# Synchronisation of the gated-linear-attention tail (sample state loads, per-head output norm), with debug hooks removed

A Trainium2 kernel in raw Bass, reviewed for correctness before it was run.

## The reference

~~~python
import math
import jax, jax.numpy as jnp
from jax import lax
import numpy as np
D_MODEL = 1024
BATCH = 1
SEQ = 512
DEPTH = 2
DEC_BATCH = 8
DEC_SEQ = 4
PAST_LEN = 2048
PAGE_SIZE = 128
N_META = 16
N_EVEN = (DEPTH + 1) // 2
N_ODD = DEPTH // 2
A_HEADS = 8
A_HEAD_DIM = D_MODEL // 16
A_KV_HEADS = 2
A_GROUP = A_HEADS // A_KV_HEADS
A_WIDTH = A_HEADS * A_HEAD_DIM
IDX_HEADS = 8
IDX_DIM = 64
TOPK_MAX = 256
Q_BLOCK = 128
POOL_WINDOWS = (2, 4, 8, 16)
POOL_GROUPS = 4
POOL_WIDTH = D_MODEL // 2
POOL_GROUP_DIM = POOL_WIDTH // POOL_GROUPS
POOL_BUF = 15
EVEN_SIZES = (A_WIDTH, A_KV_HEADS * A_HEAD_DIM, A_KV_HEADS * A_HEAD_DIM, IDX_HEADS * IDX_DIM, IDX_DIM, IDX_HEADS, POOL_WIDTH)
EVEN_IN = A_WIDTH + 2 * A_KV_HEADS * A_HEAD_DIM + IDX_HEADS * IDX_DIM + IDX_DIM + IDX_HEADS + POOL_WIDTH
EVEN_MIX = A_WIDTH + POOL_WIDTH
GLA_HEADS = 4
GLA_DK = D_MODEL // 2 // GLA_HEADS
GLA_DV = D_MODEL // GLA_HEADS
GLA_GATE_RANK = 16
GLA_GATE_NORM = 16.0
GLA_CHUNK = 64
ODD_SIZES = (GLA_HEADS * GLA_DK, GLA_HEADS * GLA_DK, GLA_HEADS * GLA_DV, GLA_HEADS * GLA_DV, GLA_GATE_RANK)
ODD_IN = 2 * GLA_HEADS * GLA_DK + 2 * GLA_HEADS * GLA_DV + GLA_GATE_RANK
ODD_MIX = GLA_HEADS * GLA_DV
D_FF = ((8 * D_MODEL + 3 * 256 - 1) // (3 * 256)) * 256
NORM_EPS = 1e-6
kernel_name = 'dsa_pool_gla_meta_hybrid_step'
def rmsnorm(x, g):
    xf = x.astype(jnp.float32)
    y = xf * lax.rsqrt(jnp.mean(xf * xf, axis=-1, keepdims=True) + NORM_EPS)
    return (y * g.astype(jnp.float32)).astype(x.dtype)
def split_cols(p, sizes):
    out, off = [], 0
    for s in sizes:
        out.append(p[..., off:off + s])
        off += s
    return out
def swiglu(h, wg, wu, wd):
    return (jax.nn.silu(h @ wg) * (h @ wu)) @ wd
def dsa_core(q, qi, wi, qpos, kidx, gather_kv, topk):
    B, T = q.shape[:2]
    Lk = kidx.shape[1]
    s = jnp.einsum('bthd,bsd->bths', qi.astype(jnp.float32), kidx.astype(jnp.float32))
    score = jnp.einsum('bths,bth->bts', jax.nn.relu(s), wi.astype(jnp.float32))
    vis = jnp.arange(Lk)[None, :] <= qpos[:, None]
    score = jnp.where(vis[None], score, -jnp.inf)
    _, idx = lax.top_k(score, topk)
    valid = idx <= qpos[None, :, None]
    k_sel, v_sel = gather_kv(idx)
    qg = q.reshape(B, T, A_KV_HEADS, A_GROUP, A_HEAD_DIM)
    logits = jnp.einsum('btkgd,btjkd->btkgj', qg, k_sel).astype(jnp.float32) * (A_HEAD_DIM ** -0.5)
    logits = jnp.where(valid[:, :, None, None, :], logits, -jnp.inf)
    p = jax.nn.softmax(logits, axis=-1).astype(v_sel.dtype)
    o = jnp.einsum('btkgj,btjkd->btkgd', p, v_sel)
    return o.reshape(B, T, A_WIDTH)
def rows_gather(src, idx):
    return jax.vmap(lambda sb, ib: sb[ib])(src, idx)
def dsa_prompt(q, k, v, qi, ki, wi):
    B, L = q.shape[:2]
    topk = min(TOPK_MAX, L // 4)
    nb = -(-L // Q_BLOCK)
    Lpad = nb * Q_BLOCK
    pad = lambda t: jnp.pad(t, [(0, 0), (0, Lpad - L)] + [(0, 0)] * (t.ndim - 2))
    qp, qip, wip = pad(q), pad(qi), pad(wi)
    gather = lambda idx: (rows_gather(k, idx), rows_gather(v, idx))
    def block(start):
        sl = lambda t: lax.dynamic_slice_in_dim(t, start, Q_BLOCK, axis=1)
        qpos = start + jnp.arange(Q_BLOCK)
        return dsa_core(sl(qp), sl(qip), sl(wip), qpos, ki, gather, topk)
    out = lax.map(block, jnp.arange(nb) * Q_BLOCK)
    return jnp.moveaxis(out, 0, 1).reshape(B, Lpad, A_WIDTH)[:, :L]
def dsa_sample(q, k_new, v_new, qi, ki_new, wi, pool_k, pool_v, pool_ki, page_table):
    DB, T = q.shape[:2]
    past = page_table.shape[1] * PAGE_SIZE
    topk = min(TOPK_MAX, (past + T) // 4)
    ki_past = pool_ki[page_table].reshape(DB, past, IDX_DIM)
    ki_all = jnp.concatenate([ki_past.astype(ki_new.dtype), ki_new], axis=1)
    kflat = pool_k.reshape(-1, A_KV_HEADS, A_HEAD_DIM)
    vflat = pool_v.reshape(-1, A_KV_HEADS, A_HEAD_DIM)
    def gather(idx):
        ip = jnp.minimum(idx, past - 1)
        page = jax.vmap(lambda pt, i: pt[i])(page_table, ip // PAGE_SIZE)
        phys = page * PAGE_SIZE + ip % PAGE_SIZE
        inew = jnp.clip(idx - past, 0, T - 1)
        is_new = (idx >= past)[..., None, None]
        k_sel = jnp.where(is_new, rows_gather(k_new, inew), kflat[phys].astype(k_new.dtype))
        v_sel = jnp.where(is_new, rows_gather(v_new, inew), vflat[phys].astype(v_new.dtype))
        return k_sel, v_sel
    qpos = past + jnp.arange(T)
    return dsa_core(q, qi, wi, qpos, ki_all, gather, topk)
def multiscale_pool(u, prefix, pos, w_grp, scale):
    B, T, C = u.shape
    ext = jnp.concatenate([prefix, u], axis=1)
    extf = ext.astype(jnp.float32)
    cs = jnp.pad(jnp.cumsum(extf, axis=1), ((0, 0), (1, 0), (0, 0)))
    end = cs[:, POOL_BUF + 1:]
    outs = []
    for g, w in enumerate(POOL_WINDOWS):
        sl = slice(g * POOL_GROUP_DIM, (g + 1) * POOL_GROUP_DIM)
        start = cs[:, POOL_BUF + 1 - w:POOL_BUF + 1 - w + T, sl]
        cnt = jnp.minimum(w, pos + 1).astype(jnp.float32)[None, :, None]
        outs.append((end[..., sl] - start) / cnt - extf[:, POOL_BUF:, sl])
    d = jnp.stack(outs, axis=2).astype(u.dtype)
    y = jnp.einsum('btgc,gce->btge', d, w_grp).reshape(B, T, C)
    return y * scale, ext[:, -POOL_BUF:]
def even_project(h, w_in):
    B, T, _ = h.shape
    q, k, v, qi, ki, wi, u = split_cols(h @ w_in, EVEN_SIZES)
    return (q.reshape(B, T, A_HEADS, A_HEAD_DIM), k.reshape(B, T, A_KV_HEADS, A_HEAD_DIM),
            v.reshape(B, T, A_KV_HEADS, A_HEAD_DIM), qi.reshape(B, T, IDX_HEADS, IDX_DIM), ki, wi, u)
def even_prompt(h, w_in, w_out, pw, ps):
    B, L, _ = h.shape
    q, k, v, qi, ki, wi, u = even_project(h, w_in)
    oa = dsa_prompt(q, k, v, qi, ki, wi)
    prefix = jnp.zeros((B, POOL_BUF, POOL_WIDTH), u.dtype)
    ob, buf = multiscale_pool(u, prefix, jnp.arange(L), pw, ps)
    y = jnp.concatenate([oa.astype(h.dtype), ob], axis=-1) @ w_out
    return y, k, v, ki, buf
def even_sample(h, pool_k, pool_v, pool_ki, buf0, page_table, w_in, w_out, pw, ps):
    T = h.shape[1]
    q, k, v, qi, ki, wi, u = even_project(h, w_in)
    past = page_table.shape[1] * PAGE_SIZE
    oa = dsa_sample(q, k, v, qi, ki, wi, pool_k, pool_v, pool_ki, page_table)
    ob, buf = multiscale_pool(u, buf0.astype(u.dtype), past + jnp.arange(T), pw, ps)
    y = jnp.concatenate([oa.astype(h.dtype), ob], axis=-1) @ w_out
    return y, k, v, ki, buf
def gla_scan(q, k, v, loga, S, chunk):
    B, T, H, DK = q.shape
    DV = v.shape[-1]
    n = T // chunk
    to_chunks = lambda t: jnp.moveaxis(t.astype(jnp.float32).reshape(B, n, chunk, H, t.shape[-1]), 1, 0)
    causal = jnp.tril(jnp.ones((chunk, chunk), bool))[None, :, :, None, None]
    def step(S, xs):
        qc, kc, vc, gc = xs
        b = jnp.cumsum(gc, axis=1)
        o_inter = jnp.einsum('bthd,bhde->bthe', qc * jnp.exp(b), S)
        diff = b[:, :, None] - b[:, None, :]
        decay = jnp.exp(jnp.where(causal, diff, -jnp.inf))
        att = jnp.einsum('bthd,bshd,btshd->bths', qc, kc, decay)
        o_intra = jnp.einsum('bths,bshe->bthe', att, vc)
        bl = b[:, -1]
        S = jnp.exp(bl)[..., None] * S + jnp.einsum('bshd,bshe->bhde', kc * jnp.exp(bl[:, None] - b), vc)
        return S, o_inter + o_intra
    S, o = lax.scan(step, S.astype(jnp.float32), (to_chunks(q), to_chunks(k), to_chunks(v), to_chunks(loga)))
    return jnp.moveaxis(o, 0, 1).reshape(B, T, H, DV), S
def gla_project(h, w_in, wgu, bg):
    B, T, _ = h.shape
    q, k, v, g, gd = split_cols(h @ w_in, ODD_SIZES)
    q = q.reshape(B, T, GLA_HEADS, GLA_DK) * (GLA_DK ** -0.5)
    k = k.reshape(B, T, GLA_HEADS, GLA_DK)
    v = v.reshape(B, T, GLA_HEADS, GLA_DV)
    loga = jax.nn.log_sigmoid((gd @ wgu + bg).astype(jnp.float32)) / GLA_GATE_NORM
    return q, k, v, g, loga.reshape(B, T, GLA_HEADS, GLA_DK)
def gla_output(o, g, gn, w_out, dtype):
    B, T = o.shape[:2]
    on = rmsnorm(o, gn).astype(dtype)
    on = on * jax.nn.silu(g.reshape(B, T, GLA_HEADS, GLA_DV))
    return on.reshape(B, T, ODD_MIX) @ w_out
def odd_prompt(h, w_in, wgu, bg, gn, w_out):
    B, L, _ = h.shape
    q, k, v, g, la = gla_project(h, w_in, wgu, bg)
    S0 = jnp.zeros((B, GLA_HEADS, GLA_DK, GLA_DV), jnp.float32)
    head = lambda t: t[:, :N_META]
    tail = lambda t: t[:, N_META:]
    o_m, S = gla_scan(head(q), head(k), head(v), head(la), S0, N_META)
    o_r, S = gla_scan(tail(q), tail(k), tail(v), tail(la), S, math.gcd(GLA_CHUNK, L - N_META))
    o = jnp.concatenate([o_m, o_r], axis=1)
    return gla_output(o, g, gn, w_out, h.dtype), S.astype(h.dtype)
def odd_sample(h, S0, w_in, wgu, bg, gn, w_out):
    T = h.shape[1]
    q, k, v, g, la = gla_project(h, w_in, wgu, bg)
    o, S = gla_scan(q, k, v, la, S0, math.gcd(GLA_CHUNK, T))
    return gla_output(o, g, gn, w_out, h.dtype), S.astype(h.dtype)
def setup_inputs(seed: int = 0) -> dict:
    key = jax.random.key(seed)
    ks = jax.random.split(key, 26)
    nrm = lambda k, shape, s: jax.random.normal(k, shape, jnp.float32) * s
    n_pages = PAST_LEN // PAGE_SIZE
    n_used = DEC_BATCH * n_pages
    n_pool = n_used + max(1, n_used // 4)
    page_table = jax.random.permutation(ks[0], n_pool)[:n_used].reshape(DEC_BATCH, n_pages).astype(jnp.int32)
    out_s = (2 * DEPTH) ** -0.5
    return {
        'x_prompt': nrm(ks[1], (BATCH, SEQ, D_MODEL), 1.0),
        'x_sample': nrm(ks[2], (DEC_BATCH, DEC_SEQ, D_MODEL), 1.0),
        'cache_k': nrm(ks[3], (N_EVEN, n_pool, PAGE_SIZE, A_KV_HEADS, A_HEAD_DIM), 1.0),
        'cache_v': nrm(ks[4], (N_EVEN, n_pool, PAGE_SIZE, A_KV_HEADS, A_HEAD_DIM), 1.0),
        'cache_kidx': nrm(ks[5], (N_EVEN, n_pool, PAGE_SIZE, IDX_DIM), 1.0),
        'state_pool': nrm(ks[6], (N_EVEN, DEC_BATCH, POOL_BUF, POOL_WIDTH), 1.0),
        'state_gla': nrm(ks[7], (N_ODD, DEC_BATCH, GLA_HEADS, GLA_DK, GLA_DV), 1.0),
        'page_table': page_table,
        'meta_tokens': nrm(ks[8], (N_META, D_MODEL), 1.0),
        'norm_mix': 1.0 + nrm(ks[9], (DEPTH, D_MODEL), 0.05),
        'norm_ffn': 1.0 + nrm(ks[10], (DEPTH, D_MODEL), 0.05),
        'norm_final': 1.0 + nrm(ks[11], (D_MODEL,), 0.05),
        'w_in_even': nrm(ks[12], (N_EVEN, D_MODEL, EVEN_IN), D_MODEL ** -0.5),
        'w_out_even': nrm(ks[13], (N_EVEN, EVEN_MIX, D_MODEL), EVEN_MIX ** -0.5 * out_s),
        'pool_w': nrm(ks[14], (N_EVEN, POOL_GROUPS, POOL_GROUP_DIM, POOL_GROUP_DIM), POOL_GROUP_DIM ** -0.5),
        'pool_scale': 1.0 + nrm(ks[15], (N_EVEN, POOL_WIDTH), 0.1),
        'w_in_odd': nrm(ks[16], (N_ODD, D_MODEL, ODD_IN), D_MODEL ** -0.5),
        'gla_w_gate_up': nrm(ks[17], (N_ODD, GLA_GATE_RANK, GLA_HEADS * GLA_DK), GLA_GATE_RANK ** -0.5),
        'gla_b_gate': nrm(ks[18], (N_ODD, GLA_HEADS * GLA_DK), 0.1),
        'gla_norm': 1.0 + nrm(ks[19], (N_ODD, GLA_DV), 0.05),
        'w_out_odd': nrm(ks[20], (N_ODD, ODD_MIX, D_MODEL), ODD_MIX ** -0.5 * out_s),
        'ffn_w_gate': nrm(ks[21], (DEPTH, D_MODEL, D_FF), D_MODEL ** -0.5),
        'ffn_w_up': nrm(ks[22], (DEPTH, D_MODEL, D_FF), D_MODEL ** -0.5),
        'ffn_w_down': nrm(ks[23], (DEPTH, D_FF, D_MODEL), D_FF ** -0.5 * out_s),
    }
def reference(x_prompt, x_sample, cache_k, cache_v, cache_kidx, state_pool, state_gla, page_table,
              meta_tokens, norm_mix, norm_ffn, norm_final, w_in_even, w_out_even, pool_w, pool_scale,
              w_in_odd, gla_w_gate_up, gla_b_gate, gla_norm, w_out_odd, ffn_w_gate, ffn_w_up, ffn_w_down):
    B = x_prompt.shape[0]
    meta = jnp.broadcast_to(meta_tokens.astype(x_prompt.dtype)[None], (B, N_META, D_MODEL))
    xp = jnp.concatenate([meta, x_prompt], axis=1)
    xs = x_sample
    kp_l, vp_l, kip_l, bp_l, ks_l, vs_l, kis_l, bs_l, Sp_l, Ss_l = [], [], [], [], [], [], [], [], [], []
    for l in range(DEPTH):
        hp = rmsnorm(xp, norm_mix[l])
        hs = rmsnorm(xs, norm_mix[l])
        if l % 2 == 0:
            e = l // 2
            yp, kp, vp, kip, bp = even_prompt(hp, w_in_even[e], w_out_even[e], pool_w[e], pool_scale[e])
            ys, kss, vss, kis, bs = even_sample(hs, cache_k[e], cache_v[e], cache_kidx[e], state_pool[e], page_table,
                                                w_in_even[e], w_out_even[e], pool_w[e], pool_scale[e])
            kp_l.append(kp); vp_l.append(vp); kip_l.append(kip); bp_l.append(bp)
            ks_l.append(kss); vs_l.append(vss); kis_l.append(kis); bs_l.append(bs)
        else:
            o = l // 2
            yp, Sp = odd_prompt(hp, w_in_odd[o], gla_w_gate_up[o], gla_b_gate[o], gla_norm[o], w_out_odd[o])
            ys, Ss = odd_sample(hs, state_gla[o], w_in_odd[o], gla_w_gate_up[o], gla_b_gate[o], gla_norm[o], w_out_odd[o])
            Sp_l.append(Sp); Ss_l.append(Ss)
        xp = xp + yp
        xs = xs + ys
        xp = xp + swiglu(rmsnorm(xp, norm_ffn[l]), ffn_w_gate[l], ffn_w_up[l], ffn_w_down[l])
        xs = xs + swiglu(rmsnorm(xs, norm_ffn[l]), ffn_w_gate[l], ffn_w_up[l], ffn_w_down[l])
    y_prompt = rmsnorm(xp, norm_final)[:, N_META:]
    y_sample = rmsnorm(xs, norm_final)
    return (y_prompt, y_sample,
            jnp.stack(kp_l), jnp.stack(vp_l), jnp.stack(kip_l),
            jnp.stack(ks_l), jnp.stack(vs_l), jnp.stack(kis_l),
            jnp.stack(bp_l), jnp.stack(bs_l),
            jnp.stack(Sp_l), jnp.stack(Ss_l))
_drawn_inputs = setup_inputs
def setup_inputs(seed=0):
    import zlib
    import numpy as np
    out = dict(_drawn_inputs(seed))
    spreads = {}
    factors = {'gla_norm': 4.21}
    for name, (base, spread) in spreads.items():
        noise = np.random.default_rng([zlib.crc32(name.encode()), seed]).standard_normal(out[name].shape)
        drawn = base * np.exp(spread * noise) if base else spread * noise
        out[name] = __import__('jax').numpy.asarray(drawn.astype(out[name].dtype))
    for name, factor in factors.items():
        out[name] = (out[name] * factor).astype(out[name].dtype)
    return out
~~~

## The kernel before

This version deadlocked:

~~~text
DeadlockException: Deadlock detected!
simulate(): machine quiescent with 8 timeline(s) still parked — deadlock:
  core 0 I-1149: parked on SemWait { wait: SyncWait { sync_type: semaphore, id: 207, ant_name: Some("lev_q"), wait_mode: sem_ge_imm, wait_value: Some(14), wait_reg: None }, receive_overhead_ns: 0 }
  core 0 I-1636: parked on SemWait { wait: SyncWait { sync_type: semaphore, id: 108, ant_name: Some("hi_done"), wait_mode: sem_ge_reg, wait_value: None, wait_reg: Some("Pool_tmp_1633") }, receive_overhead_ns: 35 }
  core 0 I-1637: parked on DeviceAcquire { device: Engine { engine: Pool, component: WAIT_STAGE }, role: OTHER, parts: DeviceParts { mask: 65535, mode: 0 } }
  core 0 I-2858: parked on SemWait { wait: SyncWait { sync_type: semaphore, id: 232, ant_name: Some("oi_ev"), wait_mode: sem_ge_imm, wait_value: Some(1), wait_reg: None }, receive_overhead_ns: 8 }
  core 0 I-2860: parked on DeviceAcquire { device: Engine { engine: Activation, component: WAIT_STAGE }, role: OTHER, parts: DeviceParts { mask: 65535, mode: 0 } }
  core 0 I-2862: parked on DeviceAcquire { device: Engine { engine: Activation, component: WAIT_STAGE }, role: OTHER, parts: DeviceParts { mask: 65535, mode: 0 } }
  core 0 I-4793: parked on SemWait { wait: SyncWait { sync_type: semaphore, id: 230, ant_name: Some("su_done"), wait_mode: sem_ge_imm, wait_value: Some(1), wait_reg: None }, receive_overhead_ns: 11 }
[cut]
~~~

Parts that the change does not touch are left out, as marked.

~~~python
from contextlib import ExitStack
import concourse.bass as bass
from concourse import mybir
ALU = mybir.AluOpType
ACT = mybir.ActivationFunctionType
F32 = mybir.dt.float32
F32R = mybir.dt.float32r
BF16 = mybir.dt.bfloat16
I32 = mybir.dt.int32
AX = mybir.AxisListType
ds = bass.ds
P = 128
D = 1024
KC = D // P
META = 16
SEQ = 512
LP = META + SEQ
DB, DT = 8, 4
NS = DB * DT
R = LP + NS
HALF = R // 2
RB = 112
NRB = R // RB
LAST = LP - (NRB - 1) * RB
EPS = 1e-6
HD = 64
NH, NKV, GRP = 8, 2, 4
IH = 8
PAST, PAGE = 2048, 128
NPG = PAST // PAGE
SKEYS = PAST + NS
TOPK_P = min(256, LP // 4)
TOPK_S = min(256, (PAST + DT) // 4)
PADS = -TOPK_P % 8
ROUNDS_P = (TOPK_P + PADS) // 8
ROUNDS_S = TOPK_S // 8
PAD_SCORE, HIDDEN, TAKEN, TAKEN_CUT = 3.0e38, -1.0e38, -3.3e38, -3.2e38
NEG = -1.0e30
SCALE = HD ** -0.5
PB = 15
EXT = PB + LP
SEG = PB + DT
UEW = EXT + DB * SEG
FF = 2816
FT = FF // P
F_A, F_B = 12, 10
GH, GDK, GDV = 4, 128, 256
LEAD = 48
CH = 64
GW = LEAD + R
NCH = 10
GWP = NCH * CH
LEVELS = (64, 32, 16, 8, 4, 2)
GNORM = 16.0
C_ID, C_ONE, C_A8, C_DM, C_EX, C_VN, C_FN, C_INV = 0, 128, 256, 384, 448, 704, 736, 768
C_EPS = 832
C_A = 834
G_ONE, G_MASK, G_RST, G_SB = 0, 128, 128 + 7 * 64, 128 + 7 * 64 + GWP
C_G = G_SB + DB
EVEN_SLABS = [(768, 256), (1024, 256), (512, 256), (1280, 72), (0, 256), (256, 256), (1352, 256), (1608, 256)]
EVEN_TILES = [2, 2, 2, 1, 2, 2, 2, 2]
# ... lines 62 to 68 left out
class Gemm:
    def __init__(self, kind, slab0, use0, use1, iters, kcs=(KC, KC), **more):
        self.kind, self.slab0, self.use0, self.use1, self.iters, self.kcs = kind, slab0, use0, use1, iters, kcs
        self.done0 = use0 - (1 if use0 <= use1 + 1 else 2)
        self.slabs = 2 * iters
        self.more = more
def plan():
    out = {}
    s, u0, u1 = len(EVEN_SLABS), 8, 7
    def add(name, kind, iters, kcs=(KC, KC), uses=2, **more):
        nonlocal s, u0, u1
        g = Gemm(kind, s, u0, u1, iters, kcs, **more)
        out[name] = g
        s += 2 * iters
        u0 += uses * iters
        u1 += uses * iters
    def ffn(l):
        add(f"up{l}a", "up", 6, layer=l, f0=0)
        add(f"down{l}a", "down", 4, (6, 6), 1, layer=l, k0=0)
        add(f"up{l}b", "up", 5, layer=l, f0=F_A)
        add(f"down{l}b", "down", 4, (5, 5), 1, layer=l, k0=F_A)
    add("out0", "out", 2, layer=0)
    ffn(0)
    out["gd"] = Gemm("gd", s, u0, u1, 0)
    s += 1
    u0 += 1
    add("oq", "odd", 1, c0=0)
    add("okv", "odd", 3, c0=512)
    add("og", "odd", 2, c0=2048)
    add("out1", "out", 2, layer=1)
    ffn(1)
    return out, s
def trunk(nc, t, o, debug=None):
    gemms, n_slabs = plan()
    norm_cols = {"mix0": 0, "mix1": 8, "ffn0": 16, "ffn1": 24, "final": 32}
    COL_PS, COL_BG, COL_GN = 40, 44, 48
    with ExitStack() as ctx:
        def sem(name):
            return ctx.enter_context(nc.semaphore(name))
        def sb(name, shape, dt):
            return ctx.enter_context(nc.sbuf_tensor(name, shape, dt))
        XT = sb("XT", [P, KC, R], F32)
        HHI = sb("HHI", [P, KC, R], F32R)
        HLO = sb("HLO", [P, KC, R], F32R)
        RAW = sb("RAW", [P, 2, KC, 256], F32)
        WHI = sb("WHI", [P, 2, KC, 256], F32R)
        WLO = sb("WLO", [P, 2, KC, 256], F32R)
        CA = sb("CA", [P, C_A], F32)
        COLS = sb("COLS", [P, 50], F32)
        IDB = sb("IDB", [P, P], BF16)
        EXB = sb("EXB", [NS, 2, P], BF16)
        NRM = sb("NRM", [P, 6, R], F32)
        base = nc.sbuf_base
        SQ, HT, RT, RR = NRM[:, 0:2, :], NRM[:, 2:4, :], NRM[:, 4, :], NRM[:, 5, :]
        PS = ctx.enter_context(nc.psum_tensor("PS", [P, 8, 512], F32))
        top = [0]
        def region(name, shape, dt, at=None):
            size = {F32: 4, F32R: 4, BF16: 2, I32: 4}[dt]
            n = size
# ... lines 128 to 136 left out
        XROW, _, _ = region("XROW", [RB, NRB, D], F32, z_at)
        KN, _, _ = region("KN", [P, 2, NPG, P], F32, z_at)
        KTS, _, _ = region("KTS", [P, PAST], F32, kit_at)
        SR, sr_at, _ = region("SR", [P, SKEYS], F32)
        PA, _, _ = region("PA", [P, 2, UEW], F32, sr_at)
        PD, _, _ = region("PD", [P, R], F32, sr_at + (2 * UEW * 4 + 31) // 32 * 32)
# ... lines 143 to 145 left out
        SS, _, _ = region("SS", [NS, SKEYS], F32)
        NMS, _, _ = region("NMS", [NS, SKEYS], BF16)
        QT, _, _ = region("QT", [P, 4, R], F32)
        KT, _, _ = region("KT", [P, R], F32)
        KX, _, _ = region("KX", [P, R], F32)
        VT, _, _ = region("VT", [P, R], F32)
        KID, _, _ = region("KID", [P, R], F32)
        WIT, _, _ = region("WIT", [8, R], F32)
        KVR, _, _ = region("KVR", [RB, 6, 320], F32)
# ... lines 155 to 157 left out
        NM, _, _ = region("NM", [RB, NRB, LP], BF16)
        QIS, _, _ = region("QIS", [P, DB, IH, DT], F32)
        WSEL, _, _ = region("WSEL", [P, 2, NS], F32)
        WIR, _, _ = region("WIR", [RB, NRB, IH], F32)
        M8, _, _ = region("M8", [RB, 4, 8], F32)
        M8S, _, _ = region("M8S", [NS, 8], F32)
        ST, _, _ = region("ST", [RB, 3, NRB * NH], F32)
        STS, _, _ = region("STS", [P, 8], F32)
        VEC, _, _ = region("VEC", [50, P], F32)
        SPN, _, _ = region("SPN", [DB * PB, 512], F32)
        PW, _, _ = region("PW", [P, 4, P], F32)
        PTB, _, _ = region("PTB", [1, DB * NPG], I32)
        QBD, _, _ = region("QBD", [P, DB, 2, GRP * DT], F32)
        UN, _, _ = region("UN", [P, 4, NS], F32)
        even_top = top[0]
        RL = nc.alloc_sbuf_tensor_at("RL", [RB, 2, LP], F32, offset=base - 6 * R * 4)
        PR = nc.alloc_sbuf_tensor_at("PR", [RB, 2, LP], F32, offset=base - 6 * R * 4)
        PT = nc.alloc_sbuf_tensor_at("PT", [RB, 2, NRB, RB], F32, offset=base - 6 * R * 4 + 2 * LP * 4)
        UO = nc.alloc_sbuf_tensor_at("UO", [NS, 2, 512], F32, offset=base - 6 * R * 4 + 2 * LP * 4 + 2 * NRB * RB * 4)
        top[0] = 0
        AHI, _, _ = region("AHI", [P, F_A, R], F32R)
        ALO, _, _ = region("ALO", [P, F_A, R], F32R)
        SG, _, _ = region("SG", [P, 2, R], F32)
        AT, _, _ = region("AT", [P, 2, R], F32)
        ffn_top = top[0]
        CG, _, _ = region("CG", [P, C_G], F32)
        WGU, _, _ = region("WGU", [16, GH * GDK], F32)
        GD, _, _ = region("GD", [16, R], F32)
        BC, _, odd_a = region("BC", [P, GH, GW], F32)
        top[0] = 0
        G, _, _ = region("G", [P, 16, GW], F32)
        ATT, _, _ = region("ATT", [P, 2, GW], F32)
        STATE, _, _ = region("STATE", [P, 2, GH, GDV], F32)
        LK, _, _ = region("LK", [P, 2, 2, GW], F32)
        assert top[0] <= ffn_top
        top[0] = odd_a
        EB, _, _ = region("EB", [P, GH, NCH - 1 + DB], F32)
        VR, _, _ = region("VR", [P, 2, 2 * GDV], F32)
        KR, _, _ = region("KR", [P, 2, 2 * GDK], F32)
        KB, shared, _ = region("KB", [96, 2, 2 * GDK], F32)
        shared = top[0]
        LQ, _, _ = region("LQ", [P, 2, 2, GW], F32)
        odd_top = top[0]
        top[0] = shared
        SIN, _, _ = region("SIN", [P, 2, GH, GDV], F32)
        SNEW, _, _ = region("SNEW", [P, 2, GH, GDV], F32)
        odd_top = max(odd_top, top[0])
        LE = NRM[:, :, :].rearrange("p a n -> p (a n)")[:, 0:4 * GW].rearrange("p (s h n) -> p s h n", s=2, h=2)
        GSC = NRM[:, 0:2, :]
        GRR = NRM[:, 2:6, :]
        YR, _, _ = region("YR", [RB, 4, 512], F32, 0)
        print("SBUF: base", base, "even", even_top, "ffn", ffn_top, "odd", odd_top, "end", base + max(even_top, ffn_top, odd_top), "avail", nc.sbuf_bytes_remaining)
        IDN = CA[:, C_ID:C_ID + P]
        ONE = CA[:, C_ONE:C_ONE + P]
        acc = [PS[:, 0:2, :], PS[:, 2:4, :]]
        def halves(a, n=P):
            return acc[a][0:n, :, 0:HALF]
        def halved(ap):
            return ap.rearrange("p (a n) -> p a n", a=2)
        in_consts, in_vecs, in_x, in_pt, in_spn, in_pw = (sem(n) for n in ("in_consts", "in_vecs", "in_x", "in_pt", "in_spn", "in_pw"))
        raw_in = [sem("raw_in0"), sem("raw_in1")]
        hi_done, lo_done, slab_used = sem("hi_done"), sem("lo_done"), sem("slab_used")
        acc_done, acc_free = sem("acc_done"), [sem("acc_free0"), sem("acc_free1")]
        vec_tr, cols_ready, x_tr, xe_d, xe_a = (sem(n) for n in ("vec_tr", "cols_ready", "x_tr", "xe_d", "xe_a"))
        sq_ready, sq_used, rt_ready, rr_ready, ht_ready, hhi_ready, h_ready = (
            sem(n) for n in ("sq_ready", "sq_used", "rt_ready", "rr_ready", "ht_ready", "hhi_ready", "h_ready"))
        casts = sem("casts")
        wi_tr, wir_ready, wsel_ready, qis_ready = (sem(n) for n in ("wi_tr", "wir_ready", "wsel_ready", "qis_ready"))
        il_ready, relu_done, sc_done, sc_masked, pads_set = (sem(n) for n in ("il_ready", "relu_done", "sc_done", "sc_masked", "pads_set"))
        kidx_in = [sem(f"kidx_in{i}") for i in range(4)]
        kit_tr, kit_ready, ss_done, sr_done, comb_done, comb_evac = (
            sem(n) for n in ("kit_tr", "kit_ready", "ss_done", "sr_done", "comb_done", "comb_evac"))
        tk, nm_ready, nm_final, tks, nms_ready, newscore = (sem(n) for n in ("tk", "nm_ready", "nm_final", "tks", "nms_ready", "newscore"))
# ... lines 231 to 253 left out
        NCP = NCH - 1
        WP = NCP * CH
        block = ctx.enter_context(nc.Block())
        a0, n_a = {}, 0
        for g in gemms.values():
            a0[g] = n_a
            n_a += 2 * g.iters if g.kind == "up" else 0
        def after(g, act_side=False):
            per = 1 if g.kind == "down" else 2
            return [(acc_free[0], g.use0 + per * g.iters), (acc_free[1], g.use1 + per * g.iters)]
# ... lines 264 to 273 left out
        def _(sp):
            sp.dma_start(CA[:, :], t["consts_a"]).then_inc(in_consts, 16)
            row = 0
            for name, n in (("norm_mix", 16), ("norm_ffn", 16), ("norm_final", 8), ("pool_scale", 4), ("gla_b_gate", 4), ("gla_norm", 2)):
# ... lines 278 to 344 left out
            load_pair(gemms["out0"], 0)
            def store(dst, src):
                sp.dma_start(dst, src).then_inc(out_done, 16)
                n_out[0] += 1
# ... lines 349 to 356 left out
                store(dst, KVR[0:NS, 5, lo:lo + n])
            store(o["new_pool_sample"][0][:, 0:PB - DT, :], t["state_pool"][0][:, DT:PB, :])
            sp.wait_ge(uo_ready, 2)
            store(o["new_pool_prompt"][0, 0], UO[0:PB, 0, :])
            for b in range(DB):
                store(o["new_pool_sample"][0, b, PB - DT:PB, :], UO[DT * b:DT * b + DT, 1, :])
            for q, (g, v, b) in enumerate(kv_order()):
                if q == 0:
                    sp.wait_ge(kit_tr, 16)
                if q >= 2:
                    if kv_order()[q - 2][1]:
                        sp.wait_ge(spv, sum(1 for x in kv_order()[:q - 1] if x[1]))
                    else:
                        sp.wait_ge(kts_tr, 4 * sum(1 for x in kv_order()[:q - 1] if not x[1]))
                src = t["cache_v" if v else "cache_k"]
                with sp.Fori(0, NPG) as pg:
                    phys = sp.value_load(PTB[0:1, ds(b * NPG + pg, 1)], min_val=0, max_val=src.shape[1] - 1)
                    sp.dma_start(KN[:, q % 2, ds(pg, 1), :], src[0, ds(phys, 1), :, :, :].rearrange("a p h d -> p a (h d)")).then_inc(kv_in[q % 2], 16)
            load_pair(gemms["out0"], 1)
            for name in ("up0a", "down0a", "up0b", "down0b"):
                load_all(gemms[name])
            if debug:
                for sm, v in after(gemms["down0b"]):
                    sp.wait_ge(sm, v)
                store(o["dbg"], XT[:, :, :])
            w_odd = t["w_in_odd"][0].rearrange("(k p) n -> p k n", p=P)
            sp.dma_start(CG[:, :], t["consts_g"]).then_inc(in_cg, 16)
            sp.dma_start(WGU[:, :], t["gla_w_gate_up"][0]).then_inc(in_wgu, 16)
            load(gemms["gd"].slab0, w_odd[:, :, 3072:3088], KC, 16)
            load_all(gemms["oq"])
            load_all(gemms["okv"])
            load_pair(gemms["og"], 0)
            sgla = t["state_gla"][0]
            for b in range(DB):
                if b == 0:
                    sp.wait_ge(lev_q, 14)
                    sp.wait_ge(qe_ready, 2)
                if b >= 2:
                    sp.wait_ge(sn_ready, GH * (b - 1))
                    sp.wait_ge(oi_done, b - 1)
                sp.dma_start(SIN[:, b % 2, :, :], sgla[b].rearrange("h d e -> d h e")).then_inc(st_in[b % 2], 16)
                if b:
                    sp.wait_ge(sn_ready, GH * b)
                    sp.dma_start(o["new_gla_sample"][0, b - 1].rearrange("h d e -> d h e"), SNEW[:, (b - 1) % 2, :, :]).then_inc(st_out[(b - 1) % 2], 16)
            sp.wait_ge(sn_ready, GH * DB)
            sp.dma_start(o["new_gla_sample"][0, DB - 1].rearrange("h d e -> d h e"), SNEW[:, 1, :, :]).then_inc(st_out[1], 16)
            sp.wait_ge(s_new, GH * NCP)
            store(o["new_gla_prompt"][0, 0].rearrange("h d e -> d h e"), STATE[:, NCP % 2, :, :])
            load_pair(gemms["og"], 1)
            for name in ("out1", "up1a", "down1a", "up1b", "down1b"):
                load_all(gemms[name])
            for n in range(2 * NRB):
                c4, i = divmod(n, NRB)
                sp.wait_ge(yr_ready, n + 1)
                cols = slice(512 * c4, 512 * c4 + 512)
                first = META if i == 0 else 0
                m = RB if i < NRB - 1 else LAST
# ... lines 414 to 423 left out
        def _(pool):
# ... lines 425 to 438 left out
            for i in range(1, NRB):
                m, nk = blk(i)
                pool.wait_ge(sc_done, IH * i)
                v = SC[0:m, i - 1, RB * i:RB * i + m]
                pool.affine_select(out=v, in_=v, pattern=[[-1, m]], compare_op=ALU.is_ge, fill=HIDDEN, base=0, channel_multiplier=1).then_inc(sc_masked, 1)
            pool.wait_ge(ss_done, 8)
            pool.wait_ge(qis_ready, 4)
# ... lines 446 to 450 left out
            v = NM[:, 0, 0:RB]
            pool.affine_select(out=v, in_=v, pattern=[[-1, RB]], compare_op=ALU.is_ge, fill=NEG, base=0, channel_multiplier=1).then_inc(nm_final, 1)
            pool.wait_ge(acc_free[0], 8)
            pool.wait_ge(acc_free[1], 7)
            pool.wait_ge(sp_ready, 1)
            pool.wait_ge(comb_done, 10)
            for g in range(4):
# ... lines 458 to 480 left out
                if g == 0:
                    for i in range(1, NRB):
                        m, nk = blk(i)
                        pool.wait_ge(nm_ready, i)
                        v = NM[0:m, i, RB * i:RB * i + m]
                        pool.affine_select(out=v, in_=v, pattern=[[-1, m]], compare_op=ALU.is_ge, fill=NEG, base=0, channel_multiplier=1).then_inc(nm_final, 1)
            for name in ("out0", "up0a", "down0a", "up0b", "down0b"):
                lo_loop(gemms[name])
            for sm, v in after(gemms["down0b"]):
                pool.wait_ge(sm, v)
            pool.memset(G[:, :, 0:LEAD], 0.0)
            pool.memset(LQ[:, :, :, :], 0.0)
# ... lines 493 to 497 left out
            lo_loop(gemms["okv"])
            def split_heads(ap, size):
                return ap.rearrange("p h (b x) -> p h b x", x=size)
            for u in range(12):
# ... lines 502 to 517 left out
        def _(act):
# ... lines 519 to 528 left out
            def norm(name):
# ... lines 530 to 532 left out
                for c in range(KC):
                    if KC * n + c >= 2:
                        act.wait_ge(sq_used, KC * n + c - 1)
                    act.activation(SQ[:, c % 2, :], XT[:, c, :], ACT.Square).then_inc(sq_ready, 1)
                act.wait_ge(sq_used, KC * (n + 1))
                act.activation(halved(RT), PS[:, 6:8, 0:HALF], ACT.Sqrt, bias=CA[:, C_EPS:C_EPS + 1]).then_inc(rt_ready, 1)
                if name == "final":
                    return
# ... lines 541 to 544 left out
            for g in range(1, 10, 2):
                act.wait_ge(x_tr, g + 1)
                i, c4 = g // 2, g % 2
                act.activation(XT[:, 4 * c4:4 * c4 + 4, RB * i:RB * i + RB], PS[:, g % 4, 0:4 * RB].rearrange("p (c r) -> p c r", c=4), ACT.Copy).then_inc(xe_a, 1)
            act.wait_ge(cols_ready, 1)
            norm("mix0")
# ... lines 551 to 628 left out
            def exps(n):
# ... lines 630 to 634 left out
                act.activation(PR[0:m, n % 2, 0:nk].rearrange("p (a n) -> p a n", a=2), PS[0:m, 4 + 2 * (n % 2):6 + 2 * (n % 2), 0:nk // 2],
                               ACT.Exp, bias=ST[0:m, 0, n:n + 1], accum_out=ST[0:m, 1, n:n + 1]).then_inc(exp_done, 1)
            def pt_copy(n):
                i, h = divmod(n, NH)
# ... lines 639 to 652 left out
            NST = NRB * NH
            exps(0)
            for n in range(NST):
# ... lines 656 to 660 left out
                if n % NH == NH - 1 and n // NH < 4:
                    g = n // NH
                    act.wait_ge(y_done, g + 1)
                    act.activation(halved(HHI[:, 4 + g, :]), PS[:, 0:2, 0:HALF], ACT.Copy, scale=COLS[:, COL_PS + g:COL_PS + g + 1]).then_inc(yhi, 1)
            o_hi(NST - 1)
            ce = Count(kts_evac)
            for g in range(2):
# ... lines 668 to 678 left out
                act.activation(SR[:, 0:PAST], PS[:, 0:4, :].rearrange("p a n -> p (a n)"), ACT.Exp, bias=STS[:, 2:3], accum_out=STS[:, 3:4])
                act.activation(SR[:, PAST:SKEYS], PS[:, 4, 0:NS], ACT.Exp, bias=STS[:, 2:3], accum_out=STS[:, 4:5]).then_inc(sexp, 1)
                for u in range(5):
                    if u % 2 == 0:
# ... lines 683 to 689 left out
                for kv in range(2):
                    for par in range(2):
                        for c in range(2):
                            act.activation(HHI[64 * par:64 * par + 64, 2 * kv + c, LP + 16 * g:LP + 16 * g + 16].rearrange("p (b t) -> p b t", b=4),
                                           src[64 * kv:64 * kv + 64, kv, 2 * c + par, :, :], ACT.Copy).then_inc(sohi, 1)
            def out_rows(g, final=False):
                with act.Fori(0, g.iters - final) as i:
                    hi_at(g, i, 1)
# ... lines 698 to 700 left out
            def up_rows(g):
                with act.Fori(0, g.iters) as i:
                    hi_at(g, i, 1)
                    for j in range(2):
                        act.wait_ge(*tile_done(g, j, 2 * i, 2 * i))
                        act.activation(halved(SG[:, j, :]), halves(j), ACT.Silu).then_inc(acc_free[j], 1)
                    hi_at(g, i, 2)
                    for j in range(2):
# ... lines 709 to 718 left out
            act.wait_ge(slab_used, gd.slab0 + 1)
            act.activation(halved(GD[:, :]), acc[0][0:16, :, 0:HALF], ACT.Copy).then_inc(acc_free[0], 1)
            def odd_rows(g, t0, scale=1.0):
                with act.Fori(0, g.iters) as i:
# ... lines 723 to 728 left out
            for h in range(GH):
                L = GSC[:, h % 2, :]
                act.wait_ge(la_mm, h + 1)
                if h >= 2:
                    act.wait_ge(la_sub, h - 1)
                act.activation(halved(L), PS[:, 4 + 2 * (h % 2):6 + 2 * (h % 2), 0:HALF], ACT.Abs, bias=COLS[:, COL_BG + h:COL_BG + h + 1]).then_inc(la_abs, 1)
                act.wait_ge(la_abs, h + 1)
                act.activation(L, L, ACT.Exp, scale=-1.0).then_inc(la_act, 1)
                act.wait_ge(la_act, 2 * h + 1)
                act.activation(L, L, ACT.Ln, bias=1.0).then_inc(la_act, 1)
            odd_rows(gemms["okv"], 4)
            for u in range(12):
# ... lines 741 to 743 left out
                v = LE[:, u % 2, :, 0:w]
                act.activation(v, v, ACT.Exp, scale=1.0 / GNORM).then_inc(lev_x, 1)
            act.wait_ge(b_ready, GH)
            act.activation(EB[:, :, 0:NCP], BC[:, :, CH - 1:WP:CH], ACT.Exp, scale=1.0 / GNORM)
            act.activation(EB[:, :, NCP:NCP + DB], BC[:, :, WP + DT - 1:GW:DT], ACT.Exp, scale=1.0 / GNORM).then_inc(eb_ready, 1)
            for hp in range(2):
                act.wait_ge(kh_e, hp + 1)
                act.activation(LE[:, hp, :, :], LE[:, hp, :, :], ACT.Exp, scale=1.0 / GNORM).then_inc(kh_x, 1)
                act.wait_ge(att_done, 14)
                act.wait_ge(lev_q, 12)
                act.activation(LQ[:, hp, :, :], BC[:, 2 * hp:2 * hp + 2, :], ACT.Exp, scale=1.0 / GNORM).then_inc(qe_x, 1)
            for c in range(NCH):
                m = CH if c < NCP else NS
                act.wait_ge(vk_tr, c + 1)
                if c >= 2:
                    act.wait_ge(o_done, c - 1)
                for par in range(2):
                    act.activation(VR[64 * par:64 * par + m, c % 2, :], PS[0:m, par, :], ACT.Copy)
                for par in range(2):
                    ins = act.activation(KR[64 * par:64 * par + m, c % 2, :], PS[0:m, 2, 2 * GDK * par:2 * GDK * par + 2 * GDK], ACT.Copy)
                ins.then_inc(vk_ev, 1)
            for h in range(GH):
                for e in range(2):
                    n = 2 * h + e
                    act.wait_ge(oi_ev, 1)
                    if n >= 2:
                        act.wait_ge(osq_used, n - 1)
                    act.activation(GSC[:, n % 2, :], G[:, 8 + n, LEAD:GW], ACT.Square).then_inc(osq_ready, 1)
            for h in range(GH):
                act.wait_ge(osq_used, 2 * h + 2)
                act.activation(halved(GRR[:, h, :]), PS[:, 4 + 2 * (h % 2):6 + 2 * (h % 2), 0:HALF], ACT.Sqrt, bias=CA[:, C_EPS:C_EPS + 1]).then_inc(ort, 1)
            g = gemms["og"]
            for i in range(2):
                for q in range(2):
                    hi_at(g, i, q + 1)
                    n = 2 * i + q
                    for j in range(2):
                        act.wait_ge(*tile_done(g, j, n, n))
                        if n:
                            act.wait_ge(gate_ready, 2 * (n - 1) + j + 1)
                        else:
                            act.wait_ge(osq_used, 8)
                        act.activation(halved(GSC[:, j, :]), halves(j), ACT.Silu).then_inc(acc_free[j], 1)
            for c in range(KC):
                act.wait_ge(gate_ready, c + 1)
                act.wait_ge(slab_used, g.slab0 + 4)
                act.activation(HHI[:, c, :], G[:, 8 + c, LEAD:GW], ACT.Copy).then_inc(o2hi, 1)
            out_rows(gemms["out1"])
            norm("ffn1")
            for name in ("up1a", "down1a", "up1b", "down1b"):
                g = gemms[name]
                up_rows(g) if g.kind == "up" else out_rows(g, name == "down1b")
# ... lines 796 to 803 left out
        def _(dve):
            dve.wait_ge(vec_tr, 1)
            dve.tensor_copy(COLS[:, :], PS[:, 4, 0:50]).then_inc(cols_ready, 1)
            for g in range(0, 10, 2):
                dve.wait_ge(x_tr, g + 1)
                i, c4 = g // 2, g % 2
                dve.tensor_copy(XT[:, 4 * c4:4 * c4 + 4, RB * i:RB * i + RB], PS[:, g % 4, 0:4 * RB].rearrange("p (c r) -> p c r", c=4)).then_inc(xe_d, 1)
            dve.tensor_copy(IDB[:, :], IDN)
            dve.tensor_copy(EXB[:, :, :], CA[0:NS, C_EX:C_EX + 2 * P].rearrange("p (g n) -> p g n", g=2)).then_inc(casts, 1)
            def norm(name):
                n, col = norm_no[name], norm_cols[name]
# ... lines 815 to 819 left out
                def ht(c):
                    if KC * n + c >= 2:
                        dve.wait_ge(h_ready, KC * n + c - 1)
                    dve.scalar_tensor_tensor(HT[:, c % 2, :], XT[:, c, :], COLS[:, col + c:col + c + 1], RR, ALU.mult, ALU.mult).then_inc(ht_ready, 1)
                def lo(c):
                    dve.wait_ge(hhi_ready, KC * n + c + 1)
                    dve.tensor_tensor(HLO[:, c, :], HT[:, c % 2, :], HHI[:, c, :].bitcast(F32), ALU.subtract).then_inc(h_ready, 1)
                dve.wait_ge(cols_ready, 1)
                if name == "final":
                    for c in range(KC):
                        dve.scalar_tensor_tensor(XT[:, c, :], XT[:, c, :], COLS[:, col + c:col + c + 1], RR, ALU.mult, ALU.mult).then_inc(ht_ready, 1)
                    return
                ht(0)
# ... lines 833 to 837 left out
            for s in range(2):
                dve.wait_ge(slab_used, s + 1)
                dve.tensor_copy(halved(QIT[:, 2 * s + 1, :]), halves(1)).then_inc(acc_free[1], 1)
            dve.wait_ge(acc_free[0], 2)
            dve.wait_ge(acc_free[1], 2)
# ... lines 843 to 846 left out
            dve.wait_ge(slab_used, 3)
            dve.tensor_copy(halved(VT[:, :]), halves(1)).then_inc(acc_free[1], 1)
            dve.wait_ge(wi_tr, 1)
            dve.tensor_copy(WIR[:, 0:4, :], PS[0:RB, 4, 0:32].rearrange("p (i h) -> p i h", i=4))
            dve.tensor_copy(WIR[0:LAST, 4, :], PS[0:LAST, 4, 32:40]).then_inc(wir_ready, 1)
            for g in range(2):
                dve.tensor_tensor(WSEL[:, g, :], PS[:, 5, 0:NS], CA[:, C_DM + NS * g:C_DM + NS * g + NS], ALU.mult).then_inc(wsel_ready, 1)
            dve.wait_ge(wir_ready, 1)
            dve.wait_ge(pads_set, 1)
            for i in range(1, NRB):
                m, nk = blk(i)
                for h in range(IH):
# ... lines 859 to 862 left out
                    if h == 0:
                        dve.tensor_scalar(s, RL[0:m, n % 2, 0:nk], w, None, ALU.mult).then_inc(sc_done, 1)
                    else:
                        dve.wait_ge(sc_done, n)
                        dve.scalar_tensor_tensor(s, RL[0:m, n % 2, 0:nk], w, s, ALU.mult, ALU.add).then_inc(sc_done, 1)
            dve.wait_ge(sc_masked, 4)
            def top8(i, before):
                m, nk = blk(i)
                if before is not None:
                    dve.wait_ge(tk, before)
                dve.max(M8[0:m, i - 1, :], SC[0:m, i - 1, 0:nk + PADS]).then_inc(tk, 1)
            def take8(i, found):
                m, nk = blk(i)
# ... lines 876 to 891 left out
            dve.wait_ge(comb_evac, 10)
            dve.tensor_tensor(SS[:, PAST:SKEYS], SS[:, PAST:SKEYS], CA[0:NS, C_VN:C_VN + NS], ALU.mult).then_inc(newscore, 1)
            dve.wait_ge(newscore, 1)
            dve.tensor_tensor(SS[:, PAST:SKEYS], SS[:, PAST:SKEYS], CA[0:NS, C_FN:C_FN + NS], ALU.add).then_inc(newscore, 1)
            dve.memset(QBD[:, :, :, :], 0.0).then_inc(qbd_ready, 1)
            dve.wait_ge(qbd_ready, 1)
# ... lines 898 to 904 left out
            def sample_round(r):
                if r:
                    dve.wait_ge(tks, 2 * r)
                else:
                    dve.wait_ge(newscore, 2)
                dve.max(M8S[:, :], SS[:, :]).then_inc(tks, 1)
                dve.wait_ge(tks, 2 * r + 1)
                dve.match_replace(out=SS[:, :], in_to_replace=M8S[:, :], in_values=SS[:, :], imm_value=TAKEN).then_inc(tks, 1)
            def row_max(n):
                i, h = divmod(n, NH)
                m, nk = blk(i)
                dve.wait_ge(lg_ready, n + 1)
                dve.tensor_reduce(ST[0:m, 0, n:n + 1], PS[0:m, 4 + 2 * (n % 2):6 + 2 * (n % 2), 0:nk // 2], AX.XY, ALU.max, negate=True).then_inc(mx_ready, 1)
            def scale_rows(n):
                i, h = divmod(n, NH)
# ... lines 920 to 923 left out
                v = PR[0:m, n % 2, 0:nk]
                dve.tensor_scalar(v, v, ST[0:m, 2, n:n + 1], None, ALU.mult).then_inc(pr_ready, 1)
            def o_lo(n):
                i, h = divmod(n, NH)
# ... lines 928 to 931 left out
            NST = NRB * NH
            row_max(0)
            for n in range(NST):
# ... lines 935 to 939 left out
                if n % NH == NH - 1 and n // NH < 4:
                    g = n // NH
                    dve.wait_ge(yhi, g + 1)
                    dve.scalar_tensor_tensor(halved(HLO[:, 4 + g, :]), PS[:, 0:2, 0:HALF], COLS[:, COL_PS + g:COL_PS + g + 1],
                                             halved(HHI[:, 4 + g, :].bitcast(F32)), ALU.mult, ALU.subtract).then_inc(ylo, 1)
                if n < ROUNDS_S:
                    sample_round(n)
# ... lines 947 to 949 left out
            for g in range(2):
# ... lines 951 to 959 left out
                dve.wait_ge(slg_mask, g + 1)
                dve.tensor_reduce(STS[:, 0:1], PS[:, 0:4, :], AX.XY, ALU.max, negate=True).then_inc(smx, 1)
                dve.tensor_reduce(STS[:, 1:2], PS[:, 4, 0:NS], AX.X, ALU.max, negate=True).then_inc(smx, 1)
                dve.wait_ge(smx, 3 * g + 2)
                dve.tensor_tensor(STS[:, 2:3], STS[:, 0:1], STS[:, 1:2], ALU.min).then_inc(smx, 1)
# ... lines 965 to 968 left out
                dve.wait_ge(sstat, 2 * g + 2)
                dve.tensor_scalar(SR[:, :], SR[:, :], STS[:, 6:7], None, ALU.mult).then_inc(sp_norm, 1)
                for u in (1, 3):
                    dve.wait_ge(spt_tr, 5 * g + u + 1)
# ... lines 973 to 1174 left out
        def _(pe):
# ... lines 1176 to 1336 left out
            NST = NRB * NH
# ... lines 1338 to 1356 left out
            for g in range(2):
# ... lines 1358 to 1397 left out
                for b4 in range(4):
# ... lines 1399 to 1402 left out
                    pe.matmul(PS[:, 5, 32 * b4:32 * b4 + 32], KVR[0:NS, 5, P:2 * P], PTS[0:NS, NPG, 32 * b4:32 * b4 + 32], start=False, stop=True).then_inc(spv, 1)
            def slab_loop(g, xhi, xlo, ready=None):
                with pe.Fori(0, g.iters) as i:
                    for q in range(2):
                        pe.wait_ge(lo_done, g.slab0 + 2 * i + q + 1)
                        for j in range(2):
                            pe.wait_ge(acc_free[j], (g.use0, g.use1)[j] + 2 * i + q)
                            tile_rows(j, (g.slab0 + q) % 2, P * j, range(KC), 0, xhi, xlo, True, True, ready if q == 0 and j == 0 else None).then_inc(slab_used if j else acc_done, 1)
            def down_loop(g):
                kc = g.kcs[0]
# ... lines 1413 to 1426 left out
            slab_loop(gemms["out0"], HHI, HLO)
            def ffn(l):
                norm(f"ffn{l}")
                n = norm_no[f"ffn{l}"]
# ... lines 1431 to 1457 left out
            for v in range(14):
                hp, n = divmod(v, 7)
                if n < 6:
                    u = 6 * hp + n
                    pe.wait_ge(lev_q, u + 1)
                    pe.wait_ge(lev_k, u + 1)
                    qs, ks = LQ[:, u % 2], LK[:, u % 2]
# ... lines 1465 to 1537 left out
            for h in range(GH):
                if h >= 2:
                    pe.wait_ge(ort, h - 1)
                for e in range(2):
                    n = 2 * h + e
                    pe.wait_ge(osq_ready, n + 1)
                    for half in range(2):
                        ins = pe.matmul(PS[:, 4 + 2 * (h % 2) + half, 0:HALF], CG[:, G_ONE:G_ONE + P], GSC[:, n % 2, HALF * half:HALF * half + HALF], start=e == 0, stop=e == 1)
                    ins.then_inc(osq_used, 1)
            slab_loop(gemms["og"], HHI, HLO)
            pe.wait_ge(o2lo, KC)
# ... lines 1549 to 1560 left out
INS = ["x_prompt", "x_sample", "cache_k", "cache_v", "cache_kidx", "state_pool", "state_gla", "page_table", "meta_tokens",
       "norm_mix", "norm_ffn", "norm_final", "w_in_even", "w_out_even", "pool_w", "pool_scale", "w_in_odd", "gla_w_gate_up",
       "gla_b_gate", "gla_norm", "w_out_odd", "ffn_w_gate", "ffn_w_up", "ffn_w_down"]
OUTS = [("y_prompt", (1, SEQ, D)), ("y_sample", (DB, DT, D)),
# ... lines 1565 to 1581 left out
    a[0:NS, C_VN:C_VN + NS] = seen
    a[0:NS, C_FN:C_FN + NS] = np.where(seen, 0.0, HIDDEN)
    for g in range(4):
        w = 2 << g
        a[:, C_INV + 16 * g:C_INV + 16 * g + 16] = 1.0 / np.minimum(w, np.arange(16) + 1.0)
    a[:, C_EPS] = EPS
    c = np.zeros((P, C_G), np.float32)
    c[:, G_ONE:G_ONE + P] = 1.0 / GDV
    s, q = np.arange(CH)[:, None], np.arange(CH)[None, :]
    for n, size in enumerate(LEVELS):
        same = s // size == q // size
        c[0:CH, G_MASK + CH * n:G_MASK + CH * n + CH] = same & (s % size < size // 2) & (q % size >= size // 2)
    c[0:CH, G_MASK + CH * 6:G_MASK + CH * 7] = s == q
    rst = np.ones(GWP)
    rst[0:LEAD + LP:CH] = 0
    rst[LEAD + LP::DT] = 0
    c[:, G_RST:G_RST + GWP] = rst
    c[0:NS, G_SB:G_SB + DB] = np.arange(NS)[:, None] // DT == np.arange(DB)[None, :]
    c[CH:P, G_MASK:G_MASK + 7 * CH] = c[0:CH, G_MASK:G_MASK + 7 * CH]
    c[CH:P, G_SB:G_SB + DB] = c[0:CH, G_SB:G_SB + DB]
    return a, c
def make(inputs, debug=False):
    import concourse.bacc as bacc
    import numpy as np
    nc = bacc.Bacc("TRN2", target_bir_lowering=False, num_devices=1, dynamic_dma_scratch_size=1024)
    arrays, ins, outs = {}, {}, {}
    for name in INS:
        a = np.ascontiguousarray(inputs[name])
        arrays["in_" + name] = a
        ins[name] = nc.dram_tensor("in_" + name, a.shape, mybir.dt.from_np(a.dtype), kind="ExternalInput").ap()
    for name, a in zip(("consts_a", "consts_g"), shape_constants()):
        arrays["in_" + name] = a
        ins[name] = nc.dram_tensor("in_" + name, a.shape, mybir.dt.from_np(a.dtype), kind="ExternalInput").ap()
    for name, shape in OUTS:
        outs[name] = nc.dram_tensor("out_" + name, shape, F32, kind="ExternalOutput").ap()
    if debug:
        outs["dbg"] = nc.dram_tensor("out_dbg", (P, KC, R), F32, kind="ExternalOutput").ap()
    trunk(nc, ins, outs, debug)
    return nc, arrays
def kernel(**inputs):
    from concourse.bass_utils import run_bass_kernel_spmd
    nc, arrays = make(inputs)
    r = run_bass_kernel_spmd(nc, [arrays], core_ids=[0])
    return tuple(r.results[0]["out_" + name] for name, _ in OUTS)
~~~

## The change

The change lets the odd layer run through to the end. The sync engine starts loading the sample states into `SIN` once `qe_ready` shows that the aliased `LQ` buffer is finished with. The scalar engine takes each head's square root one head behind its squares, so that the tensor engine gets its PSUM banks back in time for the next head but one. The debug output, its parameter and the SBUF print are removed.

~~~diff
--- before.py
+++ after.py
@@ -97,9 +97,9 @@
     add("og", "odd", 2, c0=2048)
     add("out1", "out", 2, layer=1)
     ffn(1)
     return out, s
-def trunk(nc, t, o, debug=None):
+def trunk(nc, t, o):
     gemms, n_slabs = plan()
     norm_cols = {"mix0": 0, "mix1": 8, "ffn0": 16, "ffn1": 24, "final": 32}
     COL_PS, COL_BG, COL_GN = 40, 44, 48
     with ExitStack() as ctx:
@@ -205,9 +205,8 @@
         LE = NRM[:, :, :].rearrange("p a n -> p (a n)")[:, 0:4 * GW].rearrange("p (s h n) -> p s h n", s=2, h=2)
         GSC = NRM[:, 0:2, :]
         GRR = NRM[:, 2:6, :]
         YR, _, _ = region("YR", [RB, 4, 512], F32, 0)
-        print("SBUF: base", base, "even", even_top, "ffn", ffn_top, "odd", odd_top, "end", base + max(even_top, ffn_top, odd_top), "avail", nc.sbuf_bytes_remaining)
         IDN = CA[:, C_ID:C_ID + P]
         ONE = CA[:, C_ONE:C_ONE + P]
         acc = [PS[:, 0:2, :], PS[:, 2:4, :]]
         def halves(a, n=P):
@@ -374,12 +373,8 @@
                     sp.dma_start(KN[:, q % 2, ds(pg, 1), :], src[0, ds(phys, 1), :, :, :].rearrange("a p h d -> p a (h d)")).then_inc(kv_in[q % 2], 16)
             load_pair(gemms["out0"], 1)
             for name in ("up0a", "down0a", "up0b", "down0b"):
                 load_all(gemms[name])
-            if debug:
-                for sm, v in after(gemms["down0b"]):
-                    sp.wait_ge(sm, v)
-                store(o["dbg"], XT[:, :, :])
             w_odd = t["w_in_odd"][0].rearrange("(k p) n -> p k n", p=P)
             sp.dma_start(CG[:, :], t["consts_g"]).then_inc(in_cg, 16)
             sp.dma_start(WGU[:, :], t["gla_w_gate_up"][0]).then_inc(in_wgu, 16)
             load(gemms["gd"].slab0, w_odd[:, :, 3072:3088], KC, 16)
@@ -388,9 +383,8 @@
             load_pair(gemms["og"], 0)
             sgla = t["state_gla"][0]
             for b in range(DB):
                 if b == 0:
-                    sp.wait_ge(lev_q, 14)
                     sp.wait_ge(qe_ready, 2)
                 if b >= 2:
                     sp.wait_ge(sn_ready, GH * (b - 1))
                     sp.wait_ge(oi_done, b - 1)
@@ -761,18 +755,21 @@
                     act.activation(VR[64 * par:64 * par + m, c % 2, :], PS[0:m, par, :], ACT.Copy)
                 for par in range(2):
                     ins = act.activation(KR[64 * par:64 * par + m, c % 2, :], PS[0:m, 2, 2 * GDK * par:2 * GDK * par + 2 * GDK], ACT.Copy)
                 ins.then_inc(vk_ev, 1)
+            def head_root(h):
+                act.wait_ge(osq_used, 2 * h + 2)
+                act.activation(halved(GRR[:, h, :]), PS[:, 4 + 2 * (h % 2):6 + 2 * (h % 2), 0:HALF], ACT.Sqrt, bias=CA[:, C_EPS:C_EPS + 1]).then_inc(ort, 1)
             for h in range(GH):
                 for e in range(2):
                     n = 2 * h + e
                     act.wait_ge(oi_ev, 1)
                     if n >= 2:
                         act.wait_ge(osq_used, n - 1)
                     act.activation(GSC[:, n % 2, :], G[:, 8 + n, LEAD:GW], ACT.Square).then_inc(osq_ready, 1)
-            for h in range(GH):
-                act.wait_ge(osq_used, 2 * h + 2)
-                act.activation(halved(GRR[:, h, :]), PS[:, 4 + 2 * (h % 2):6 + 2 * (h % 2), 0:HALF], ACT.Sqrt, bias=CA[:, C_EPS:C_EPS + 1]).then_inc(ort, 1)
+                if h:
+                    head_root(h - 1)
+            head_root(GH - 1)
             g = gemms["og"]
             for i in range(2):
                 for q in range(2):
                     hi_at(g, i, q + 1)
@@ -1599,9 +1596,9 @@
     c[0:NS, G_SB:G_SB + DB] = np.arange(NS)[:, None] // DT == np.arange(DB)[None, :]
     c[CH:P, G_MASK:G_MASK + 7 * CH] = c[0:CH, G_MASK:G_MASK + 7 * CH]
     c[CH:P, G_SB:G_SB + DB] = c[0:CH, G_SB:G_SB + DB]
     return a, c
-def make(inputs, debug=False):
+def make(inputs):
     import concourse.bacc as bacc
     import numpy as np
     nc = bacc.Bacc("TRN2", target_bir_lowering=False, num_devices=1, dynamic_dma_scratch_size=1024)
     arrays, ins, outs = {}, {}, {}
@@ -1613,11 +1610,9 @@
         arrays["in_" + name] = a
         ins[name] = nc.dram_tensor("in_" + name, a.shape, mybir.dt.from_np(a.dtype), kind="ExternalInput").ap()
     for name, shape in OUTS:
         outs[name] = nc.dram_tensor("out_" + name, shape, F32, kind="ExternalOutput").ap()
-    if debug:
-        outs["dbg"] = nc.dram_tensor("out_dbg", (P, KC, R), F32, kind="ExternalOutput").ap()
-    trunk(nc, ins, outs, debug)
+    trunk(nc, ins, outs)
     return nc, arrays
 def kernel(**inputs):
     from concourse.bass_utils import run_bass_kernel_spmd
     nc, arrays = make(inputs)
~~~

## The check

The check is the build for the chip, then a run in the instruction-level simulator with its race detector on. The run must end, and the outputs must be finite and agree with the reference within bounds. The ways it can end:

A. it passes
B. a data race: two accesses to the same memory (SBUF, PSUM or DRAM) that nothing orders, a PSUM bank conflict among them
C. a semaphore race: a wait that different increments can meet, or an increment or clear that is not ordered with a wait and can change what the wait sees
D. deadlock or hang: instructions wait on each other for ever, whether the build finds the cycle, the simulator stops, or the run times out
E. NaN or inf turns up in an output or on the way
F. wrong values: finite, but they differ from the reference by more than the check allows
G. a read of memory that was never written or still holds another tile's data, or an access out of bounds
H. the build refuses the kernel: no space, an operand or instruction that the hardware rules do not allow, or a check of the builder such as low-precision accumulation
I. the chip stops the program with an error

## The review, before the run

**Removed `lev_q` wait.** The level loop covers 12 units: PE waits `lev_q, u + 1` with `u = 6 * hp + n`, and ACT waits `lev_q, 12`. The old `sp.wait_ge(lev_q, 14)` fits no visible count, which agrees with SP parked there.

The wait guarded an alias. `LQ` takes 2·2·608·4 = 9728 bytes from `shared`. `SIN` takes the first 8192 of those bytes, and `SNEW` starts inside the last 1536.

What remains is `sp.wait_ge(qe_ready, 2)`. Before ACT writes the decay into `LQ` it waits `att_done, 14` (PE's reads of `LQ`) and `lev_q, 12` (its writers). It then increments `qe_x`, and `qe_ready` should follow the product. Two counts, one per `hp`, therefore imply that `LQ` is dead, provided the hidden product lands in `G` and not in `LQ`. The alias makes sense only that way.

**Squares and roots.** PE waits `ort, h - 1` for h ≥ 2. With the old order, ACT at n=6 needed `osq_used` ≥ 5, while PE at h=2 needed `ort` ≥ 1, which came only after all eight squares. That was a second deadlock behind the first.

The new order, traced:
- h=0: squares 0 and 1.
- h=1: squares 2 and 3 need `osq_used` 1 and 2; root(0) needs 2.
- h=2: squares 4 and 5 need 3 and 4, which PE gives without `ort`; root(1) needs 4.
- h=3: squares 6 and 7 need 5 and 6. PE's h=2 needs `ort` ≥ 1, already given. root(2) needs 6.
- PE's h=3 needs `ort` ≥ 2, given by root(1). root(3) needs 8.

No cycle is left.

**PSUM banks.** Head h uses banks 4–5 or 6–7 by parity. PE rewrites a pair only after the root that read it has incremented `ort`. While ACT reads root(h-1), PE fills the other pair. That satisfies the collision rule in the Trainium skill, "PSUM — Partial Sum Buffer".

**`GSC` and `GRR`.** `GSC[:, n % 2]` is rewritten after `osq_used` ≥ n-1, so its reader n-2 has finished. `GRR` and `GSC` lie over `LE`. The key product that reads `LE` should precede the transposes and recurrence, hence `oi_ev`. The gate loop rewrites `GSC` after `osq_used, 8`, then after `gate_ready, 2 * (n - 1) + j + 1`. Safe.

**State ring.** For b ≥ 2, SP waits `sn_ready, GH * (b - 1)` and `oi_done, b - 1`, so both users of `SIN[b % 2]` are done. The store of b-1 follows `GH * b`. The final prompt state is in `STATE[:, 1]` (nine chunks), as stored.

**Slabs.** SP loads `og` pair 0 before the states and pair 1 after them. ACT needs slab 2 only in its second `og` step. SP's waits between the two pairs depend on the recurrence, not on `og`, so they close no cycle.

**Debug removal.** Its store ran only with `debug` set, so `n_out` and the semaphore counts do not change on the normal path.

**Least trust.** Everything after the old stop was not reached in the failed run: sample states, gating, `out1`, the second feed-forward and the final rows. The hidden vector code holds most of it. One specific worry is the `STATE` store: `STATE` (bytes 43776–51968) lies under `ALO` (26880–53760), so `up1a` may write there only after that DMA, by an order in lines not shown. The even layer has similar aliases and evidently ran past them. Gate and normalisation numerics are fp32 and look sound; `EPS` sits inside the root.

A 0.63, B 0.12, C 0.03, D 0.08, E 0.02, F 0.09, G 0.02, H 0.005, I 0.005

Forecast: A

## The result

The version passed the check.

## Why

**The wait that stopped the earlier try.** In code order the sync engine first meets `sp.wait_ge(lev_q, 14)`, and only after it `sp.dma_start(SIN[:, b % 2, :, :], ...)`. The earlier run left it parked on `lev_q` with `wait_value: Some(14)`.

The tensor engine runs `for v in range(14)`, but in the lines shown it waits on `lev_q` only for `n < 6`, with `u = 6 * hp + n`. Its highest wait there is 12, and the scalar engine also waits `lev_q, 12`; the increments of `lev_q` are in left-out lines. Fourteen is the value that the scalar engine awaits on `att_done`, which fits one increment for each trip. The scalar engine's wait on `oi_ev` fits a recurrence that lacked its sample states; that link runs through left-out lines.

**What still protects `LQ`.** `SIN` and the start of `SNEW` lie over `LQ`, so the first load must come after the last use of `LQ`. The scalar engine waits `att_done, 14` and `lev_q, 12` before `act.activation(LQ[:, hp, :, :], ...)`, and then increments `qe_x`. `sp.wait_ge(qe_ready, 2)` should follow both products of that result.

With that chain the removed wait added nothing, even at 12. The producer of `qe_ready` is in left-out lines, but the race detector accepted the order. Dropping the `qe_ready` wait as well could have let the load overwrite `LQ` while it was in use (not run).

**The second cycle.** In the old code all eight squares come first, then all four roots. On the tensor engine, the wait `pe.wait_ge(ort, h - 1)` stands before the matmuls of head 2.

- Square n=6 needs `osq_used` at 5.
- Heads 0 and 1 give only 4.
- The fifth needs head 2, which needs `ort` at 1.
- The first root stood after the square that was waiting.

The earlier run did not show this cycle, because the scalar engine had stopped at `oi_ev`. It follows from the counts alone.

**Why the new order is free of it.** `if h: head_root(h - 1)` puts root 0 after squares 2 and 3, and root 1 after squares 4 and 5. Head 2 of the tensor engine then has `ort` at 1 in time, and head 3 has 2. Square 6 needs 5 and square 7 needs 6, both from head 2. Every root waits for `2 * h + 2`, which its own head's matmuls give.

A lag of three heads would have closed the cycle again: square 6 would stand before root 0 (not run).

**PSUM reuse.** The parity of h chooses banks 4–5 or 6–7. Head 2 starts new accumulation in banks 4–5 only after the root that read them has incremented `ort`. In the old order, dropping that wait would have let head 2 overwrite banks 4–5 before root 0 read them. In the new order square 4, which head 2 also waits for through `osq_ready`, already stands after root 0 on the scalar engine (neither was run).

**Scratch.** `GSC[:, n % 2]` is written again after `osq_used` reaches n-1, so matmuls 0 to n-2 are finished. `GRR` now gets its first rows earlier, but still after `oi_ev`, which should come after the last read of `LE` under it.

**The rest.** The debug lines ran only with `debug` set, and the removed print built nothing.

**What stays open.** No run is shown with only one of the two repairs. The producers of `qe_ready` and `oi_ev`, and the guard between the store of `STATE` and the later writes to `ALO`, are not visible. The pass says that the whole holds, not which hidden line holds it.

## On a chip

The pass does not show the accuracy of `Sqrt`, `Exp` and the other activations on silicon. The Trainium skill, "ScalarE: Activation LUTs", gives loose generation budgets for some of them (65536 ULP for `Sqrt`, 400 for `Exp`), and nothing shown says whether the simulator reproduces those errors. No chip run is shown.

## The review in hindsight

The review was right. The step that decided it was to count trips against waits: 12 units against a wait for 14, and then "ACT at n=6 needed `osq_used` ≥ 5, while PE at h=2 needed `ort` ≥ 1". The second count found a cycle that the earlier run could not reach, and the same count, walked through the new order head by head, showed it gone.

For `LQ` it leaned on what the alias must mean: "The alias makes sense only that way." The producer of `qe_ready` is left out, so this could not be checked further, and the review said on what condition it held. Its other open worry, the store of `STATE` under `ALO`, was also marked as resting on a line not shown; the detector found nothing there. There is no real flaw to name.

## What to carry to other kernels

When a wait is removed because its count can never be reached, find what it was meant to protect and check that another wait already covers it. A parked instruction can hide later faults on its engine, so after repairing one deadlock, count the loops behind it as well. Where one engine fills a two-deep buffer that another drains, write out for each trip the value each wait needs and the increment that gives it; a drain must come, on its own engine, before any wait that only the fill depending on that drain can meet.
